# Final expert combine and second layer norm: the second gated expert sum moves to TensorE and PSUM, and the norm is re-pipelined

A Trainium2 kernel in raw Bass, reviewed for correctness before it was run.

## The reference

~~~python
import math
import jax, jax.numpy as jnp
from jax import lax
import numpy as np
D_MODEL = 1024
BATCH = 1
SEQ = 512
DEPTH = 1
DEC_BATCH = 8
DEC_SEQ = 4
PAST_LEN = 4096
PAGE_SIZE = 128
N_HEADS_M = 4
HEAD_DIM_M = 256
D_MLSTM = N_HEADS_M * HEAD_DIM_M
MLSTM_CHUNK = 64
POOL_WINDOWS = (2, 4, 8, 16)
N_POOL_GROUPS = 4
POOL_GROUP_DIM = 128
D_POOL = N_POOL_GROUPS * POOL_GROUP_DIM
POOL_BUF = 15
N_EXPERTS = 16
N_EXPERT_GROUPS = 4
EXPERTS_PER_GROUP = N_EXPERTS // N_EXPERT_GROUPS
TOP_K = 2
D_EXPERT = 512
N_IN = 4 * D_MLSTM + 2 * N_HEADS_M + D_POOL + 2 * D_MODEL
ALPHA = (2 * DEPTH) ** 0.25
BETA = (8 * DEPTH) ** -0.25
LN_EPS = 1e-5
kernel_name = "xlstm_pool_moe_hybrid_step"
def _layer_norm(x, g, b):
    xf = x.astype(jnp.float32)
    mu = jnp.mean(xf, -1, keepdims=True)
    var = jnp.mean(jnp.square(xf - mu), -1, keepdims=True)
    y = (xf - mu) * lax.rsqrt(var + LN_EPS) * g.astype(jnp.float32) + b.astype(jnp.float32)
    return y.astype(x.dtype)
def _mlstm_chunk(carry, inp):
    c_prev, n_prev, m_prev = carry
    q, k, v, li, lf = inp
    L = q.shape[2]
    b = jnp.cumsum(lf, axis=-1)
    causal = jnp.tril(jnp.ones((L, L), dtype=bool))
    d = jnp.where(causal, b[..., :, None] - b[..., None, :] + li[..., None, :], -jnp.inf)
    inter = b + m_prev[..., None]
    m_t = jnp.maximum(inter, jnp.max(d, -1))
    s_inter = jnp.exp(inter - m_t)
    qk = jnp.einsum('bhtd,bhsd->bhts', q, k) * jnp.exp(d - m_t[..., None])
    num = s_inter[..., None] * jnp.einsum('bhtd,bhde->bhte', q, c_prev) + jnp.einsum('bhts,bhse->bhte', qk, v)
    den = s_inter * jnp.einsum('bhtd,bhd->bht', q, n_prev) + jnp.sum(qk, -1)
    h = num / jnp.maximum(jnp.abs(den), jnp.exp(-m_t))[..., None]
    b_last = b[..., -1]
    d_last = b_last[..., None] - b + li
    inter_last = b_last + m_prev
    m_new = jnp.maximum(inter_last, jnp.max(d_last, -1))
    w_last = jnp.exp(d_last - m_new[..., None])
    s_last = jnp.exp(inter_last - m_new)
    c_new = s_last[..., None, None] * c_prev + jnp.einsum('bhs,bhsd,bhse->bhde', w_last, k, v)
    n_new = s_last[..., None] * n_prev + jnp.einsum('bhs,bhsd->bhd', w_last, k)
    return (c_new, n_new, m_new), h
def _to_chunks(a, n_chunks, chunk):
    a = jnp.moveaxis(a, 2, 1)
    a = a.reshape(a.shape[:2] + (n_chunks, chunk) + a.shape[3:])
    return jnp.moveaxis(a, 2, 0)
def _mlstm(q, k, v, li, lf, c0, n0, m0):
    B, T, H, _ = q.shape
    chunk = math.gcd(T, MLSTM_CHUNK)
    nc = T // chunk
    xs = (_to_chunks(q, nc, chunk), _to_chunks(k, nc, chunk), _to_chunks(v, nc, chunk),
          _to_chunks(li, nc, chunk), _to_chunks(lf, nc, chunk))
    (c1, n1, m1), h = lax.scan(_mlstm_chunk, (c0, n0, m0), xs)
    h = jnp.moveaxis(h, 0, 2).reshape(B, H, T, HEAD_DIM_M)
    return jnp.swapaxes(h, 1, 2), c1, n1, m1
def _causal_pool(u, buf, start):
    B, T, _ = u.shape
    ext = jnp.concatenate([buf.astype(jnp.float32), u.astype(jnp.float32)], axis=1)
    csum = jnp.concatenate([jnp.zeros((B, 1, D_POOL), jnp.float32), jnp.cumsum(ext, axis=1)], axis=1)
    uf = ext[:, POOL_BUF:]
    pos = start + jnp.arange(T)
    off = POOL_BUF + 1
    groups = []
    for g, w in enumerate(POOL_WINDOWS):
        sl = slice(g * POOL_GROUP_DIM, (g + 1) * POOL_GROUP_DIM)
        wsum = csum[:, off:off + T, sl] - csum[:, off - w:off - w + T, sl]
        cnt = jnp.minimum(pos + 1, w).astype(jnp.float32)
        groups.append(wsum / cnt[None, :, None] - uf[..., sl])
    return jnp.concatenate(groups, axis=-1), ext[:, -POOL_BUF:]
def _moe(x, w_router, b_router, w_e_gate, w_e_up, w_e_down):
    B, T, D = x.shape
    xt = x.reshape(B * T, D)
    probs = jax.nn.softmax((xt @ w_router).astype(jnp.float32) + b_router.astype(jnp.float32), axis=-1)
    gscore = jnp.sum(lax.top_k(probs.reshape(-1, N_EXPERT_GROUPS, EXPERTS_PER_GROUP), TOP_K)[0], -1)
    gsel = jnp.argmax(gscore, axis=-1)
    in_group = (jnp.arange(N_EXPERTS) // EXPERTS_PER_GROUP)[None, :] == gsel[:, None]
    vals, idx = lax.top_k(jnp.where(in_group, probs, -1.0), TOP_K)
    wts = vals / jnp.sum(vals, -1, keepdims=True)
    gate = jnp.sum(jax.nn.one_hot(idx, N_EXPERTS, dtype=jnp.float32) * wts[..., None], axis=1)
    h = jax.nn.silu(jnp.einsum('nd,edf->nef', xt, w_e_gate)) * jnp.einsum('nd,edf->nef', xt, w_e_up)
    h = h * gate[..., None].astype(h.dtype)
    return jnp.einsum('nef,efd->nd', h, w_e_down).reshape(B, T, D)
def _layer(x, c0, n0, m0, buf, start, w_in, b_gate, hn_gain, w_pool, pool_scale, w_proj_a, w_proj_b,
           w_out, ln1_g, ln1_b, ln2_g, ln2_b, w_router, b_router, w_e_gate, w_e_up, w_e_down):
    B, T, _ = x.shape
    f32 = jnp.float32
    z = x @ w_in
    cuts = [D_MLSTM, 2 * D_MLSTM, 3 * D_MLSTM, 4 * D_MLSTM, 4 * D_MLSTM + N_HEADS_M,
            4 * D_MLSTM + 2 * N_HEADS_M, 4 * D_MLSTM + 2 * N_HEADS_M + D_POOL,
            4 * D_MLSTM + 2 * N_HEADS_M + D_POOL + D_MODEL]
    q, k, v, o, gi, gf, u, ga, gb = jnp.split(z, cuts, axis=-1)
    q = q.astype(f32).reshape(B, T, N_HEADS_M, HEAD_DIM_M)
    k = k.astype(f32).reshape(B, T, N_HEADS_M, HEAD_DIM_M) * HEAD_DIM_M ** -0.5
    v = v.astype(f32).reshape(B, T, N_HEADS_M, HEAD_DIM_M)
    li = gi.astype(f32) + b_gate[:N_HEADS_M].astype(f32)
    lf = jax.nn.log_sigmoid(gf.astype(f32) + b_gate[N_HEADS_M:].astype(f32))
    h, c1, n1, m1 = _mlstm(q, k, v, li, lf, c0.astype(f32), n0.astype(f32), m0.astype(f32))
    mu = jnp.mean(h, -1, keepdims=True)
    var = jnp.mean(jnp.square(h - mu), -1, keepdims=True)
    h = (h - mu) * lax.rsqrt(var + LN_EPS) * hn_gain.astype(f32)
    y_a = (jax.nn.sigmoid(o) * h.reshape(B, T, D_MLSTM).astype(x.dtype)) @ w_proj_a
    pooled, buf_new = _causal_pool(u, buf, start)
    pooled = jnp.einsum('btgc,gce->btge', pooled.reshape(B, T, N_POOL_GROUPS, POOL_GROUP_DIM).astype(x.dtype), w_pool)
    y_b = (pooled.reshape(B, T, D_POOL) * pool_scale) @ w_proj_b
    mix = jax.nn.sigmoid(ga) * y_a + jax.nn.sigmoid(gb) * y_b
    x = _layer_norm(ALPHA * x + mix @ w_out, ln1_g, ln1_b)
    x = _layer_norm(ALPHA * x + _moe(x, w_router, b_router, w_e_gate, w_e_up, w_e_down), ln2_g, ln2_b)
    return x, c1, n1, m1, buf_new
def _trunk(x, c_all, n_all, m_all, buf_all, start, w_in, b_gate, hn_gain, w_pool, pool_scale, w_proj_a,
           w_proj_b, w_out, ln1_g, ln1_b, ln2_g, ln2_b, w_router, b_router, w_e_gate, w_e_up, w_e_down):
    cs, ns, ms, bs = [], [], [], []
    for l in range(DEPTH):
        x, c1, n1, m1, b1 = _layer(x, c_all[l], n_all[l], m_all[l], buf_all[l], start, w_in[l], b_gate[l],
                                   hn_gain[l], w_pool[l], pool_scale[l], w_proj_a[l], w_proj_b[l], w_out[l],
                                   ln1_g[l], ln1_b[l], ln2_g[l], ln2_b[l], w_router, b_router,
                                   w_e_gate[l], w_e_up[l], w_e_down[l])
        cs.append(c1)
        ns.append(n1)
        ms.append(m1)
        bs.append(b1)
    return x, jnp.stack(cs), jnp.stack(ns), jnp.stack(ms), jnp.stack(bs)
def setup_inputs(seed: int = 0) -> dict:
    key = jax.random.key(seed)
    ks = jax.random.split(key, 24)
    nrm = jax.random.normal
    H, dh = N_HEADS_M, HEAD_DIM_M
    forget_bias = jnp.linspace(3.0, 6.0, H)[None, :] + 0.1 * nrm(ks[7], (DEPTH, H))
    input_bias = 0.1 * nrm(ks[8], (DEPTH, H))
    return {
        "x_prompt": nrm(ks[0], (BATCH, SEQ, D_MODEL), jnp.float32),
        "x_sample": nrm(ks[1], (DEC_BATCH, DEC_SEQ, D_MODEL), jnp.float32),
        "state_C": nrm(ks[2], (DEPTH, DEC_BATCH, H, dh, dh), jnp.float32) * dh ** -0.5,
        "state_n": 0.5 * nrm(ks[3], (DEPTH, DEC_BATCH, H, dh), jnp.float32),
        "state_m": 0.5 * nrm(ks[4], (DEPTH, DEC_BATCH, H), jnp.float32),
        "state_pool": nrm(ks[5], (DEPTH, DEC_BATCH, POOL_BUF, D_POOL), jnp.float32),
        "w_in": nrm(ks[6], (DEPTH, D_MODEL, N_IN), jnp.float32) * D_MODEL ** -0.5,
        "b_gate": jnp.concatenate([input_bias, forget_bias], axis=-1).astype(jnp.float32),
        "hn_gain": 1.0 + 0.02 * nrm(ks[9], (DEPTH, H, dh), jnp.float32),
        "w_pool": nrm(ks[10], (DEPTH, N_POOL_GROUPS, POOL_GROUP_DIM, POOL_GROUP_DIM), jnp.float32) * POOL_GROUP_DIM ** -0.5,
        "pool_scale": 1.0 + 0.1 * nrm(ks[11], (DEPTH, D_POOL), jnp.float32),
        "w_proj_a": nrm(ks[12], (DEPTH, D_MLSTM, D_MODEL), jnp.float32) * D_MLSTM ** -0.5,
        "w_proj_b": nrm(ks[13], (DEPTH, D_POOL, D_MODEL), jnp.float32) * D_POOL ** -0.5,
        "w_out": nrm(ks[14], (DEPTH, D_MODEL, D_MODEL), jnp.float32) * (BETA * D_MODEL ** -0.5),
        "ln1_g": 1.0 + 0.02 * nrm(ks[15], (DEPTH, D_MODEL), jnp.float32),
        "ln1_b": 0.02 * nrm(ks[16], (DEPTH, D_MODEL), jnp.float32),
        "ln2_g": 1.0 + 0.02 * nrm(ks[17], (DEPTH, D_MODEL), jnp.float32),
        "ln2_b": 0.02 * nrm(ks[18], (DEPTH, D_MODEL), jnp.float32),
        "w_router": nrm(ks[19], (D_MODEL, N_EXPERTS), jnp.float32) * D_MODEL ** -0.5,
        "b_router": 0.01 * nrm(ks[20], (N_EXPERTS,), jnp.float32),
        "w_e_gate": nrm(ks[21], (DEPTH, N_EXPERTS, D_MODEL, D_EXPERT), jnp.float32) * D_MODEL ** -0.5,
        "w_e_up": nrm(ks[22], (DEPTH, N_EXPERTS, D_MODEL, D_EXPERT), jnp.float32) * D_MODEL ** -0.5,
        "w_e_down": nrm(ks[23], (DEPTH, N_EXPERTS, D_EXPERT, D_MODEL), jnp.float32) * (BETA * D_EXPERT ** -0.5),
    }
def reference(x_prompt, x_sample, state_C, state_n, state_m, state_pool, w_in, b_gate, hn_gain, w_pool,
              pool_scale, w_proj_a, w_proj_b, w_out, ln1_g, ln1_b, ln2_g, ln2_b, w_router, b_router,
              w_e_gate, w_e_up, w_e_down):
    f32 = jnp.float32
    bp = x_prompt.shape[0]
    c0 = jnp.zeros((DEPTH, bp, N_HEADS_M, HEAD_DIM_M, HEAD_DIM_M), f32)
    n0 = jnp.zeros((DEPTH, bp, N_HEADS_M, HEAD_DIM_M), f32)
    m0 = jnp.zeros((DEPTH, bp, N_HEADS_M), f32)
    buf0 = jnp.zeros((DEPTH, bp, POOL_BUF, D_POOL), f32)
    y_prompt, c_p, n_p, m_p, pool_p = _trunk(
        x_prompt, c0, n0, m0, buf0, 0, w_in, b_gate, hn_gain, w_pool, pool_scale, w_proj_a, w_proj_b,
        w_out, ln1_g, ln1_b, ln2_g, ln2_b, w_router, b_router, w_e_gate, w_e_up, w_e_down)
    y_sample, c_s, n_s, m_s, pool_s = _trunk(
        x_sample, state_C, state_n, state_m, state_pool, PAST_LEN, w_in, b_gate, hn_gain, w_pool, pool_scale,
        w_proj_a, w_proj_b, w_out, ln1_g, ln1_b, ln2_g, ln2_b, w_router, b_router, w_e_gate, w_e_up, w_e_down)
    return (y_prompt, y_sample,
            c_p.astype(state_C.dtype), n_p.astype(state_n.dtype), m_p.astype(state_m.dtype), pool_p.astype(state_pool.dtype),
            c_s.astype(state_C.dtype), n_s.astype(state_n.dtype), m_s.astype(state_m.dtype), pool_s.astype(state_pool.dtype))
_drawn_inputs = setup_inputs
def setup_inputs(seed=0):
    import zlib
    import numpy as np
    out = dict(_drawn_inputs(seed))
    spreads = {}
    factors = {}
    for name, (base, spread) in spreads.items():
        noise = np.random.default_rng([zlib.crc32(name.encode()), seed]).standard_normal(out[name].shape)
        drawn = base * np.exp(spread * noise) if base else spread * noise
        out[name] = __import__('jax').numpy.asarray(drawn.astype(out[name].dtype))
    for name, factor in factors.items():
        out[name] = (out[name] * factor).astype(out[name].dtype)
    return out
~~~

## The kernel before

This version passed the check below.

Parts that the change does not touch are left out, as marked.

~~~python
from contextlib import ExitStack
import concourse.bass as bass
from concourse import mybir
ALU = mybir.AluOpType
ACT = mybir.ActivationFunctionType
F32 = mybir.dt.float32
F32R = mybir.dt.float32r
BF16 = mybir.dt.bfloat16
I32 = mybir.dt.int32
U32 = mybir.dt.uint32
AX = mybir.AxisListType
P = 128
DM = 1024
SEQ, DB, DT = 512, 8, 4
NS = DB * DT
N = SEQ + NS
PT = SEQ // P
NT = PT + 1
HALF = N // 2
H, DH = 4, 256
NG, GD, BUF = 4, 128, 15
NE, EG, DE = 16, 4, 512
KT = DM // P
VW = DH + 2
ALPHA = 2.0 ** 0.25
EPS = 1e-5
FAR = -1e30
EXT = BUF + SEQ + DB * (BUF + DT)
XTRA = 8
ROWS = [P] * PT + [NS]
CONST = {}
# ... lines 32 to 39 left out
CW = _const_columns()
C_O, C_U, C_O3, C_GA0, C_PB, C_PA0, C_MIX, C_WO, C_MOE = 12, 15, 17, 18, 20, 22, 23, 32, 36
RAW_SLOTS, SPLIT_SLOTS, MOE_SLOTS, EXPERT_SLOTS = 3, 3, 6, 4
CHUNK = 2048
# ... lines 44 to 60 left out
Z = _wide_order()
J_WO = Z["WO", 0]
T_COL, T_SIL, T_N, T_HEAD, T_POOL, T_PREV, T_POUT, T_NOUT, T_LOGIT, T_POS = (
    0, 1, 2, 3, 51, 52, 53, 54, 55, 56)
T_PER_HEAD = 12
OH_FIRST = (0, 4, 10, NE)
H_PER_HEAD = 18
S_ROWS = NS // 4
class Steps:
# ... lines 70 to 77 left out
    def loop(self, turn, per):
        self.base, self.count, self.per, self.turn = self.base + self.count, 0, per, turn
    def end(self, turns):
        assert self.count == self.per, (self.count, self.per)
        self.base, self.count, self.per, self.turn = self.base + self.per * turns, 0, 0, 0
def build(nc, consts, x_prompt, x_sample, state_C, state_n, state_m, state_pool, w_in, b_gate, hn_gain, w_pool,
# ... lines 84 to 88 left out
    def sem(name):
        sems[name] = ctx.enter_context(nc.semaphore(name))
        return sems[name]
    x1_rows = nc.dram_tensor("x1_rows", [N, DM], F32).ap()
    y_slots = nc.dram_tensor("y_slots", [(NE + XTRA) * P, DM], F32).ap()
# ... lines 94 to 96 left out
    WIDTH = {F32: 4, F32R: 4, BF16: 2, I32: 4, U32: 4}
# ... lines 98 to 108 left out
    def region(nbytes):
        start = cursor[0]
        cursor[0] += nbytes
        return start
    def lay(start, end, *items):
        out = []
        for name, shape, dt in items:
# ... lines 116 to 119 left out
    cst = keep("cst", [P, CW])
    def const(name, rows=P):
        a, w = CONST[name]
        return cst[0:rows, a:a + w]
# ... lines 124 to 158 left out
    XW = KT * N + 96
# ... lines 160 to 165 left out
    XT_END, HT_END = r_xt + 2 * XW * 4, r1
# ... lines 167 to 188 left out
    pool_s = place("pool_s", [DB * BUF, NG * GD], F32, r_sg + 3 * N * 4)
    r_pool = r_moe
    r_mx = r_pool + 19584
    ext, pt = lay(r_pool, r_mx, ("ext", [P, NG, EXT], F32), ("pt", [P, NG, N], F32))
    sa, sbb = lay(r_mx, end, ("sa", [P, NG, EXT], F32), ("sbb", [P, NG - 1, EXT], F32))
    pbh = place("pbh", [P, NG, N], F32R, r_mx)
    pbl = place("pbl", [P, NG, N], F32R, r_mx + size([P, NG, EXT]))
    (po,) = lay(r_mx + size([P, NG, EXT]) + size([P, NG, N]), end, ("po", [P, NG, (DB + 1) * BUF], F32))
    (yb,) = lay(r_pool, r_mx, ("yb", [P, KT, N], F32))
    (mxl,) = lay(r_pool, r_mx, ("mxl", [P, XW], F32R))
    (mxh,) = lay(r_mx, end, ("mxh", [P, XW], F32R))
    (mxs,) = lay(r_pool + XW * 4, r_mx, ("mxs", [P, KT, NS], F32))
    x1, lng, lnb = lay(r_xt, XT_END, ("x1", [P, NT, DM], F32), ("lng", [P, DM], F32), ("lnb", [P, DM], F32))
    after_ln = r_xt + NT * DM * 4 + 2 * DM * 4
    hth, htl = lay(after_ln, XT_END, ("hth", [P, 4, P], F32R), ("htl", [P, 4, P], F32R))
    raw2 = place("raw2", [P, MOE_SLOTS, CHUNK], F32, r_ht)
    assert r_ht + MOE_SLOTS * CHUNK * 4 <= r_moe
    at_route = at_raw + 2 * CHUNK * 4
    x1t = [place(f"x1t{i}", [P, KT, P], F32, at_route + i * DM * 4) for i in range(2)]
    onehot, s1, selb = lay(at_route, at_route + CHUNK * 4, ("onehot", [P, NT, 6, P], BF16), ("s1", [P, NT, NE], F32),
                           ("selb", [P, NT, NE], BF16))
    rsm, rk, before_b, ones_b, gates_ab, dest_f, dx, cnt_v, ovf, incl, obase, zero16, idx_f, ovx, tok_bf, dest_i, idx_i, idx_c, ctl = lay(
        after_ln + 2 * size([P, 4, P]), XT_END, ("rsm", [P, 6, NT * EG], F32), ("rk", [P, NT, NE], F32),
        ("before_b", [P, P], BF16), ("ones_b", [P, P], BF16), ("gates_ab", [P, 2, NT], F32), ("dest_f", [P, 2, NT], F32),
        ("dx", [P, 2, NT], F32), ("cnt_v", [P, NE], F32), ("ovf", [P, NE], F32), ("incl", [P, NE], F32),
        ("obase", [P, NE], F32), ("zero16", [P, NE], F32), ("idx_f", [P, 2 * NE], F32), ("ovx", [P, XTRA, NE], F32),
        ("tok_bf", [P, NT * 2], BF16), ("dest_i", [P, 2, NT], I32), ("idx_i", [P, NE], I32), ("idx_c", [P, 1], I32),
        ("ctl", [P, XTRA + 1], I32))
    xg0, xg1, xgh0, xgh1, xgl0, xgl1, gs, hs, ys0, ys1, oh2 = lay(
        r_moe, end, ("xg0", [P, DM], F32), ("xg1", [P, DM], F32), ("xgh0", [P, KT, P], F32R),
        ("xgh1", [P, KT, P], F32R), ("xgl0", [P, KT, P], F32R), ("xgl1", [P, KT, P], F32R), ("gs", [P, DE], F32),
        ("hs", [P, DE], F32), ("ys0", [P, DM], F32), ("ys1", [P, DM], F32), ("oh2", [P, 2, NT, P], BF16))
    lg, pr, tmp_r, sel, gate, pos = lay(
        r_moe + 9 * DM * 4 + 2 * NT * P * 2, end,
        *[(n, [P, NT, NE], F32) for n in ("lg", "pr", "tmp_r", "sel", "gate", "pos")])
    dest = lg
    xg, xgh, xgl, ys = (xg0, xg1), (xgh0, xgh1), (xgl0, xgl1), (ys0, ys1)
    last_hi = place("last_hi", [P, CHUNK], F32R, at_raw)
    last_lo = place("last_lo", [P, CHUNK], F32R, at_raw + CHUNK * 4)
    def expert_slot(n):
        s = n % EXPERT_SLOTS
        return (split_hi[:, s, :], split_lo[:, s, :]) if s < SPLIT_SLOTS else (last_hi[:], last_lo[:])
    ya_rows = place("ya_rows", [P, PT, DM], F32, at_hi)
    ya_last = place("ya_last", [P, DM], F32, at_lo)
    ya = [ya_rows[:, i, :] for i in range(PT)] + [ya_last[:]]
    (ybk,) = lay(r_moe, end, ("ybk", [P, NT, DM], F32))
    yb_ = [ybk[:, i, :] for i in range(NT)]
    psum = ctx.enter_context(nc.psum_tensor("psum", [P, 8, 512], F32))
    def wide(j):
        return psum[:, 2 * (j % 2):2 * (j % 2) + 2, :]
    def narrow(j):
        return psum[:, 4 + j % 2, :]
    def halves(j):
        return wide(j)[:, :, 0:HALF]
    id_in, cst_in, par_in, gate_in, wg_in, nn_in, spn_in, wp_in, x1in, ln_in, wr_in = (
        sem(n) for n in (
            "id_in", "cst_in", "par_in", "gate_in", "wg_in", "nn_in", "spn_in", "wp_in", "x1in", "ln_in", "wr_in"))
    x_in = [sem(f"x_in{i}") for i in range(NT)]
    raw_in = [sem(f"raw_in{i}") for i in range(RAW_SLOTS)]
    raw2_in = [sem(f"raw2_in{i}") for i in range(MOE_SLOTS)]
    c_in, c_out, cp_out, outs, m_out, n_out, pool_out = (
        sem(n) for n in ("c_in", "c_out", "cp_out", "outs", "m_out", "n_out", "pool_out"))
    w_hi, w_lo = sem("w_hi"), sem("w_lo")
    z_done, t_done, h_done = sem("z_done"), sem("t_done"), sem("h_done")
    z_free = [sem("z_free0"), sem("z_free1")]
    t_free = [sem("t_free0"), sem("t_free1")]
    h_free = [sem(f"h_free{i}") for i in range(4)]
    x_hi_ok, wgh_ok, wgl_ok, wgz_ok = (sem(n) for n in ("x_hi_ok", "wgh_ok", "wgl_ok", "wgz_ok"))
    dve, act, pool = sem("dve_step"), sem("act_step"), sem("pool_step")
    gate_m, gate_l, row_ok, em_ok, rows_dve = (
        sem(n) for n in ("gate_m", "gate_l", "row_ok", "em_ok", "rows_dve"))
    ready = sem("ready")
    diag_ok, e_ok, n_ok, qm_ok, var_ok, rstd_ok, hn_ok, c_upd, cp_ok, = (
        sem(n) for n in ("diag_ok", "e_ok", "n_ok", "qm_ok", "var_ok", "rstd_ok", "hn_ok", "c_upd", "cp_ok",
                         ))
    pt_ok, po_ok, pbh_ok, hg_ok, gh_ok, gl_ok, = (
        sem(n) for n in ("pt_ok", "po_ok", "pbh_ok", "hg_ok", "gh_ok",
                         "gl_ok", ))
    mt2_ok, mix_ok, mxh_ok, mxl_ok = (
        sem(n) for n in ("mt2_ok", "mix_ok", "mxh_ok", "mxl_ok"))
    lv_ok, lr_ok, x1_out, x1_ok = (sem(n) for n in ("lv_ok", "lr_ok", "x1_out", "x1_ok"))
    sh_ok, se_ok, sel_ok, slot_ok, oh_ok, ix_done, idx_ok, xa_ok, bf_ok = (
        sem(n) for n in ("sh_ok", "se_ok", "sel_ok", "slot_ok", "oh_ok", "ix_done", "idx_ok", "xa_ok", "bf_ok"))
    xt_done, xgh_ok, xgl_ok, w_used, sig_ok, hs_ok, hi_done, hth_ok, htl_ok, ya_ok, yd_ok, y_out = (
        sem(n) for n in ("xt_done", "xgh_ok", "xgl_ok", "w_used", "sig_ok", "hs_ok", "hi_done", "hth_ok",
                         "htl_ok", "ya_ok", "yd_ok", "y_out"))
    g_in = [sem("g_in0"), sem("g_in1")]
    ys_out = [sem("ys_out0"), sem("ys_out1")]
    oh2_ok, ix2_done, ix2_ok, held_ok = (sem(n) for n in ("oh2_ok", "ix2_done", "ix2_ok", "held_ok"))
    y15_out, last_out = sem("y15_out"), sem("last_out")
    ya_in = [sem(f"ya_in{i}") for i in range(NT)]
    yb_in = [sem(f"yb_in{i}") for i in range(NT)]
    xal_ok, dve_tail = sem("xal_ok"), sem("dve_tail")
    fin_ok, v2_ok, r2_ok = (sem(n) for n in ("fin_ok", "v2_ok", "r2_ok"))
    def z_room(eng, j):
        if j >= 2:
            eng.wait_ge(z_free[j % 2], j // 2)
    def z_evacuated(eng, j):
        eng.wait_ge(z_free[j % 2], j // 2 + 1)
    def t_room(eng, j):
        if j >= 2:
            eng.wait_ge(t_free[j % 2], j // 2)
    def t_evacuated(eng, j):
        eng.wait_ge(t_free[j % 2], j // 2 + 1)
    def state_bank(n):
        return (6, 7, 4, 5)[n if n < 2 else (n - 2) % 4]
    def states_before(h, n):
        q = n if n < 2 else (n - 2) % 4
        return (5 * h + (0 if n < 2 else 1 + (n - 2) // 4)) if q < 2 else 4 * h + (n - 2) // 4
    def state_free(n):
        return h_free[n if n < 2 else (n - 2) % 4]
    def h_room(eng, h, n):
        if states_before(h, n):
            eng.wait_ge(state_free(n), states_before(h, n))
    def h_evac(eng, h, n):
        eng.wait_ge(state_free(n), states_before(h, n) + 1)
    def chunk_end(c):
        if c < C_O:
            return Z[(("Q", c // 3, 1), ("K", c // 3, 1), ("W", c // 3))[c % 3]]
        if c < C_U:
            return Z["O", 2 * (c - C_O) + 1]
# ... lines 310 to 335 left out
    def dense_split_lo(eng, c):
        eng.wait_ge(w_hi, c + 1)
        slot = c % SPLIT_SLOTS
        nc.vector.tensor_tensor(split_lo[:, slot, :], raw[:, c % RAW_SLOTS, :], split_hi[:, slot, :].bitcast(F32),
                                ALU.subtract).then_inc(w_lo, 1)
    def product3(out, a_hi, a_lo, b_hi, b_lo, first, last):
        nc.tensor.matmul(out, a_lo, b_hi, start=first, stop=False)
# ... lines 343 to 348 left out
    PB_AT = [0, 512, 896, 1152]
    block = ctx.enter_context(nc.Block())
    @block.sync
    def _(sp):
# ... lines 353 to 438 left out
        for i in range(PT):
            sp.dma_start(x1[:, i, :], x_prompt[0, i * P:(i + 1) * P, :]).then_inc(x1in, 16)
        sp.dma_start(x1[0:NS, PT, :], x_sample.rearrange("b t d -> (b t) d")).then_inc(x1in, 16)
        sp.dma_start(lng[:], ln1_g[0].partition_broadcast(P)).then_inc(ln_in, 16)
        sp.dma_start(lnb[:], ln1_b[0].partition_broadcast(P)).then_inc(ln_in, 16)
        def expert_chunk(slot, n_wait, wt, e, half):
# ... lines 445 to 459 left out
        def store_rows():
            for i in range(NT):
                sp.wait_ge(x1_ok, i + 1)
                r = ROWS[i]
                sp.dma_start(x1_rows[i * P:i * P + r, :], x1[0:r, i, :]).then_inc(x1_out, 16)
        store_rows()
        sp.wait_ge(x1_out, 16 * NT)
        sp.dma_start(lng[:], ln2_g[0].partition_broadcast(P)).then_inc(ln_in, 16)
        sp.dma_start(lnb[:], ln2_b[0].partition_broadcast(P)).then_inc(ln_in, 16)
        sp.wait_ge(g_in[0], 16)
# ... lines 470 to 492 left out
        for i in range(NT):
            r = ROWS[i]
            sp.wait_ge(fin_ok, i + 1)
            dst = y_prompt[0, i * P:(i + 1) * P, :] if i < PT else y_sample.rearrange("b t d -> (b t) d")
            sp.dma_start(dst, x1[0:r, i, :]).then_inc(outs, 16)
        sp.wait_ge(outs, 16 * NT)
        sp.wait_ge(pool_out, 32)
# ... lines 500 to 504 left out
    def _(pl):
# ... lines 506 to 520 left out
        for b in range(0, XTRA, 4):
            pl.dma_start(y_slots[(NE + b) * P:(NE + b + 4) * P, :].rearrange("(b p) d -> p b d", p=P),
                         x_hi[:, 0:4 * DM].bitcast(F32).rearrange("p (b d) -> p b d", b=4)).then_inc(y_out, 16)
        pl.dma_start(y_slots[(NE - 1) * P:NE * P, :], x_hi[:, 0:DM].bitcast(F32)).then_inc(y15_out, 16)
        for h in range(H):
            pl.wait_ge(var_ok, h + 1)
# ... lines 527 to 578 left out
        def gather_rows(a, buf, i):
            r = ROWS[i]
            idx = bass.IndirectOffsetOnAxis(ap=dest_i[0:r, a, i:i + 1].bitcast(U32), axis=0)
            pl.indirect_dma_start(buf[i][0:r], None, y_slots, idx).then_inc((ya_in, yb_in)[a][i], 16)
        pl.wait_ge(ys_out[0], 16 * NE // 2)
        pl.wait_ge(ys_out[1], 16 * (NE // 2 - 1))
# ... lines 585 to 596 left out
    def _(ac):
# ... lines 598 to 622 left out
        def key(h, c):
# ... lines 624 to 626 left out
            nc.scalar.activation(kt[:, c, N:].rearrange("p (g n) -> p g n", g=3),
                                 halves(j)[:, 1, SEQ - HALF:].unsqueeze(1).to_broadcast([P, 3, NS]), ACT.Copy,
                                 scale=DH ** -0.5).then_inc(z_free[j % 2], 1)
        def sample_values(h):
            j = Z["W", h]
# ... lines 632 to 638 left out
        ac.wait_ge(row_ok, 1)
        nc.scalar.activation(em[:], mt[:], ACT.Exp, scale=-1.0).then_inc(em_ok, 1)
        nc.scalar.activation(w_r[:], w_r[:], ACT.Exp).then_inc(em_ok, 1)
        nc.scalar.activation(sil[:], sil[:], ACT.Exp).then_inc(em_ok, 1)
# ... lines 643 to 675 left out
        def prompt_state(h):
            if h:
                ac.wait_ge(cp_out, 16 * h)
            for dt in range(2):
                ac.wait_ge(h_done, H_PER_HEAD * h + dt + 1)
                nc.scalar.copy(cp[:, dt, :], psum[:, state_bank(dt), 0:VW]).then_inc(state_free(dt), 1)
        def gate_sig(ct):
            j, s = Z["O", ct], o_gate[ct]
# ... lines 684 to 760 left out
        for g in range(NG):
            j = Z["P", g]
            ac.wait_ge(z_done, j + 1)
            nc.scalar.activation(two(pbh[:, g, :]), halves(j), ACT.Copy, scale=pscale[:, g:g + 1]).then_inc(pbh_ok, 1)
        for ct in range(KT):
            j = Z["PB", ct]
# ... lines 767 to 804 left out
        for i in range(NT):
            r = ROWS[i]
            nc.scalar.mul(x1[0:r, i, :], x1[0:r, i, :], ALPHA).then_inc(xal_ok, 1)
        def split_x(e):
            nc.scalar.copy(xgh[e % 2][:], wide(0).rearrange("p b (q t) -> p (b q) t", q=4)).then_inc(xgh_ok, 1)
        def split_h():
            nc.scalar.copy(hth[:], psum[:, 6, :].rearrange("p (q t) -> p q t", q=4)).then_inc(hth_ok, 1)
        def gate_sigmoid():
            nc.scalar.activation(gs[:], psum[:, 2, :], ACT.Sigmoid).then_inc(sig_ok, 1)
        def store_half(e):
            nc.scalar.copy(ys[e % 2][:, 0:512], psum[:, 4, :]).then_inc(ya_ok, 1)
        ac.wait_ge(xt_done, 1)
        split_x(0)
# ... lines 818 to 826 left out
        split_h()
        def turn(e, odd, last=False, y_used=None):
            n0 = 10 if odd else 16
            more = 16 * e - (16 if odd else 32)
# ... lines 831 to 844 left out
            ac.wait_ge(hi_done, e + 1)
            split_h()
        turn(1, True)
        turn(2, False)
        with ac.Fori(1, NE // 2 - 1) as t:
            turn(2 * t + 1, True, y_used=(ys_out[0], 16 * t))
            turn(2 * t + 2, False, y_used=(ys_out[1], 16 * t))
        turn(NE - 1, True, True, y_used=(ys_out[0], 16 * (NE // 2 - 1)))
        ac.wait_ge(w_used, 6 * NE)
        ac.wait_ge(ys_out[1], 16 * (NE // 2 - 1))
        store_half(1)
        extra = ac.value_load(ctl[0:1, XTRA:XTRA + 1], min_val=0, max_val=XTRA)
        with ac.If(extra > 0):
            with ac.Fori(0, XTRA) as j:
                ac.wait_ge(xt_done, j + (NE + 1))
                split_x(0)
                for m in range(6):
                    expert_hi(m, w_used, 6 * j + (96 if m < 4 else 93 + m), 16 * j + 256)
                    if m == 3:
                        ac.wait_ge(w_used, 6 * j + 98)
                        gate_sigmoid()
                ac.wait_ge(hi_done, j + (NE + 1))
                split_h()
                ac.wait_ge(w_used, 6 * j + 102)
                store_half(0)
            ac.nop()
        ac.nop()
    @block.vector
    def _(ve_):
        v = nc.vector
        st = Steps(dve)
        def step(ins):
            ve_.wait_ge(dve, st.mark(ins))
        def bc(ap, axis, shape):
            return ap.unsqueeze(axis).to_broadcast(shape)
        v.memset(x_hi[:, KT * N:].bitcast(F32), 0.0)
        v.memset(x_lo[:, KT * N:].bitcast(F32), 0.0)
        v.memset(col[:], 0.0)
        v.memset(hmv[:], 0.0)
        v.memset(mt[:, 0:SEQ], 0.0)
        for i in range(NT):
            r, j = ROWS[i], Z["X", i]
            ve_.wait_ge(x_hi_ok, i + 1)
            dst = lambda t: t[:, 0:KT * N].rearrange("p (k t) -> p k t", k=KT)[:, :, i * P:i * P + r]
            src = wide(j).rearrange("p b (q t) -> p (b q) t", q=4)[:, :, 0:r]
            v.tensor_tensor(dst(x_lo), src, dst(x_hi).bitcast(F32), ALU.subtract).then_inc(z_free[j % 2], 1)
        ve_.wait_ge(wgh_ok, 1)
        for q in range(2):
            last = v.tensor_tensor(wg_lo[:, :, 32 * q:32 * q + H], wg_raw[:, :, q * H:(q + 1) * H],
                                   wg_hi[:, :, 32 * q:32 * q + H].bitcast(F32), ALU.subtract)
        last.then_inc(wgl_ok, 1)
        v.memset(ve[:, :, DH:DH + 1], 1.0)
        v.memset(ve[:, :, DH + 1:VW], 0.0)
        v.memset(cb[:, :, :, DH + 1:VW], 0.0)
        dense_split_lo(ve_, 0)
# ... lines 900 to 910 left out
        ve_.wait_ge(gate_l, 1)
        step(v.scalar_tensor_tensor(lf[:], lf[:], 0.0, m_r[:], ALU.min, ALU.subtract))
        samp = lambda row: row[:, SEQ:N].rearrange("p (b t) -> p b t", b=DB)
        v.tensor_tensor_scan(bcum[:, 0:SEQ], lf[:, 0:SEQ], mt[:, 0:SEQ], 0.0, ALU.add, ALU.add)
        step(v.tensor_copy(samp(bcum)[:, :, 0:1], samp(lf)[:, :, 0:1]))
        for k in range(1, DT):
            step(v.tensor_tensor(samp(bcum)[:, :, k:k + 1], samp(bcum)[:, :, k - 1:k], samp(lf)[:, :, k:k + 1], ALU.add))
        step(v.tensor_tensor(g_r[:], li[:], bcum[:], ALU.subtract))
        v.tensor_tensor_scan(m_r[:, 0:SEQ], g_r[:, 0:SEQ], g_r[:, 0:SEQ], 0.0, ALU.max, ALU.max)
        mp = m_prev[:].unsqueeze(2)
# ... lines 921 to 930 left out
        v.tensor_tensor(sil[:, 0:NS].rearrange("p (b t) -> p b t", b=DB), mp.to_broadcast([H, DB, DT]), samp(m_r),
                        ALU.subtract)
        v.tensor_tensor(sil[:, NS:NS + DB].unsqueeze(2), mp, m_last, ALU.subtract).then_inc(row_ok, 1)
        dense_split_lo(ve_, 2)
        dense_split_lo(ve_, 3)
# ... lines 936 to 951 left out
        for h in range(H):
            v.tensor_tensor(smk[:, h], bc(sb40[:, h, 0:NS], 1, [P, DB, NS]),
                            const("seq_of").rearrange("p (b t) -> p b t", b=DB), ALU.mult).then_inc(ready, 1)
        ve_.wait_ge(par_in, 48)
        ve_.wait_ge(ready, H)
# ... lines 957 to 968 left out
        def gate_low(ct):
            ve_.wait_ge(gh_ok, ct + 1)
            v.tensor_tensor(gl[:, ct, :], o_gate[ct][:], gh[:, ct, :].bitcast(F32), ALU.subtract).then_inc(gl_ok, 1)
        def decay_start(h):
            c = ch[h % 2]
# ... lines 974 to 1034 left out
        def states(h, first, end_):
            for n in range(first, end_):
                b, c = 2 * ((n - 2) % 4) + (n - 2) // 8, (n - 2) // 4 % 2
                ve_.wait_ge(h_done, H_PER_HEAD * h + n + 1)
                v.scalar_tensor_tensor(cb[:, b, c, :], cb[:, b, c, :], ch[h % 2][:, 17 + b:18 + b],
                                       psum[:, state_bank(n), 0:VW], ALU.mult, ALU.add).then_inc(state_free(n), 1)
        def norm(h):
            ve_.wait_ge(rstd_ok, h + 1)
# ... lines 1043 to 1148 left out
        for g in range(NG):
            j = Z["P", g]
            ve_.wait_ge(pbh_ok, g + 1)
            v.scalar_tensor_tensor(two(pbl[:, g, :]), halves(j), pscale[:, g:g + 1], two(pbh[:, g, :]).bitcast(F32),
                                   ALU.mult, ALU.subtract).then_inc(z_free[j % 2], 1)
        dense_split_lo(ve_, C_MIX)
        dense_split_lo(ve_, C_MIX + 1)
# ... lines 1156 to 1158 left out
        def mix(t):
# ... lines 1160 to 1168 left out
            for c in range(2):
                ve_.wait_ge(mxh_ok, 2 * t + c + 1)
                at = slice((2 * t + c) * N, (2 * t + c + 1) * N)
                v.tensor_tensor(mxl[:, at], sg[c][:], mxh[:, at].bitcast(F32), ALU.subtract).then_inc(mxl_ok, 1)
        mix(0)
        dense_split_lo(ve_, C_MIX + 2)
# ... lines 1175 to 1180 left out
        def moe_split_lo(n, hi_count):
            ve_.wait_ge(w_hi, hi_count)
            hi, lo = expert_slot(n)
            v.tensor_tensor(lo, raw2[:, n % MOE_SLOTS, :], hi.bitcast(F32), ALU.subtract).then_inc(w_lo, 1)
        v.tensor_copy(before_b[:], const("before"))
        v.tensor_copy(ones_b[:], const("ones"))
# ... lines 1187 to 1193 left out
        def row_stats(i, var_sem):
# ... lines 1195 to 1198 left out
            step(v.bn_aggr(hmv[0:r, i, :], lst[0:r, i].rearrange("p q s -> p (q s)")))
            v.tensor_scalar(hve[0:r, i:i + 1], hmv[0:r, i, 1:2], EPS, None, ALU.add).then_inc(var_sem, 1)
        step(v.memset(lg[:], 0.0))
        ve_.wait_ge(ln_in, 32)
# ... lines 1203 to 1229 left out
        step(v.tensor_reduce(mx, lg[:], AX.X, ALU.max))
        v.tensor_tensor(lg[:], lg[:], bc(mx, 2, [P, NT, NE]), ALU.subtract).then_inc(sh_ok, 1)
        ve_.wait_ge(se_ok, 1)
        def rank(out, tmp, val, groups):
# ... lines 1234 to 1253 left out
        step(v.tensor_tensor(by4(sel), by4(sel), bc(gtm, 2, [P, NT * EG, 4]), ALU.mult))
        v.tensor_tensor(selb[:], sel[:], bc(const("valid"), 2, [P, NT, NE]), ALU.mult).then_inc(sel_ok, 1)
        ve_.wait_ge(sel_ok, 1)
        step(v.tensor_tensor(sel[:], sel[:], bc(const("valid"), 2, [P, NT, NE]), ALU.mult))
# ... lines 1258 to 1318 left out
        def x_low(e):
            v.tensor_tensor(xgl[e % 2][:], wide(0).rearrange("p b (q t) -> p (b q) t", q=4),
                            xgh[e % 2][:].bitcast(F32), ALU.subtract).then_inc(xgl_ok, 1)
        def silu(done):
            ve_.wait_ge(sig_ok, done + 1)
            ve_.wait_ge(dve, st.mark(v.tensor_tensor(gs[:], psum[:, 2, :], gs[:], ALU.mult)))
        def times_up():
            v.tensor_tensor(hs[:], psum[:, 3, :], gs[:], ALU.mult).then_inc(hs_ok, 1)
        def h_low():
            v.tensor_tensor(htl[:], psum[:, 6, :].rearrange("p (q t) -> p q t", q=4), hth[:].bitcast(F32),
                            ALU.subtract).then_inc(htl_ok, 1)
        def store_half(e):
            v.tensor_copy(ys[e % 2][:, 512:DM], psum[:, 5, :]).then_inc(yd_ok, 1)
        ve_.wait_ge(xgh_ok, 1)
        x_low(0)
# ... lines 1334 to 1344 left out
        slots_of(1)
        def turn(e, odd, last=False, y_used=None):
            n0 = 8 if odd else 14
            for j in range(6):
# ... lines 1349 to 1370 left out
        with ve_.Fori(1, NE // 2 - 1) as t:
            st.loop(t - 1, 2)
            turn(2 * t + 1, True, y_used=(ys_out[0], 16 * t))
            turn(2 * t + 2, False, y_used=(ys_out[1], 16 * t))
            st.end(NE // 2 - 2)
        turn(NE - 1, True, True, y_used=(ys_out[0], 16 * (NE // 2 - 1)))
        ve_.wait_ge(w_used, 6 * NE)
        ve_.wait_ge(ys_out[1], 16 * (NE // 2 - 1))
        store_half(1)
        extra = ve_.value_load(ctl[0:1, XTRA:XTRA + 1], min_val=0, max_val=XTRA)
        with ve_.If(extra > 0):
            with ve_.Fori(0, XTRA) as j:
                st.loop(j, 5)
                bx = rsx[:, 0:1]
                step(v.tensor_copy(bx, const("block")[:, bass.ds(j, 1)]))
                step(v.tensor_scalar(bx, bx, float(P), float(NE * P), ALU.mult, ALU.add))
                step(v.tensor_scalar(dx[:], dest_f[:], bx, None, ALU.subtract))
                for a in range(2):
                    last = v.tensor_tensor(oh2[:, a], bc(const("slot"), 1, [P, NT, P]), bc(dx[:, a, :], 2, [P, NT, P]),
                                           ALU.is_equal)
                last.then_inc(oh2_ok, 1)
                ve_.wait_ge(ix2_done, j + 1)
                step(v.tensor_copy(idx_f[:, 0:2], psum[:, 7, 0:2]))
                v.scalar_tensor_tensor(idx_c[:], idx_f[:, 1:2], float(P), idx_f[:, 0:1], ALU.mult, ALU.add
                                       ).then_inc(ix2_ok, 1)
                ve_.wait_ge(xgh_ok, j + (NE + 1))
                x_low(0)
                for m in range(6):
                    moe_split_lo(m, 6 * j + (C_MOE + 97 + m))
                    if m == 3:
                        silu(j + NE)
                        ve_.wait_ge(w_used, 6 * j + 100)
                        times_up()
                        ve_.wait_ge(hth_ok, j + (NE + 1))
                        h_low()
                ve_.wait_ge(w_used, 6 * j + 102)
                store_half(0)
                st.end(XTRA)
            ve_.nop()
        ve_.nop()
        tail = Steps(dve_tail)
        def step2(ins):
            ve_.wait_ge(dve_tail, tail.mark(ins))
        def combine(i, a):
            r = ROWS[i]
            ve_.wait_ge((ya_in, yb_in)[a][i], 16)
            return v.scalar_tensor_tensor(x1[0:r, i, :], (ya, yb_)[a][i][0:r], gates_ab[0:r, a, i:i + 1], x1[0:r, i, :],
                                          ALU.mult, ALU.add)
        for i in range(NT):
            ve_.wait_ge(xal_ok, i + 1)
            last = combine(i, 0)
        step2(last)
        ve_.wait_ge(ln_in, 64)
        def stats(i):
            r = ROWS[i]
            step2(combine(i, 1))
            for q in range(2):
                last = v.bn_stats(lst[0:r, i, q, :], x1[0:r, i, 512 * q:512 * q + 512])
            step2(last)
            step2(v.bn_aggr(hmv[0:r, i, :], lst[0:r, i].rearrange("p q s -> p (q s)")))
            v.tensor_scalar(hve[0:r, i:i + 1], hmv[0:r, i, 1:2], EPS, None, ALU.add).then_inc(v2_ok, 1)
        def normal(i):
            r = ROWS[i]
            step2(v.scalar_tensor_tensor(x1[0:r, i, :], x1[0:r, i, :], hmv[0:r, i, 0:1], lng[0:r, :], ALU.subtract,
                                         ALU.mult))
            ve_.wait_ge(r2_ok, i + 1)
            v.scalar_tensor_tensor(x1[0:r, i, :], x1[0:r, i, :], hrs[0:r, i:i + 1], lnb[0:r, :], ALU.mult, ALU.add
                                   ).then_inc(fin_ok, 1)
        for i in range(NT):
            stats(i)
            normal(i)
    @block.tensor
    def _(pe):
        mm = nc.tensor.matmul
        ident = const("ident")
        def chunk(c, k, a, n, kk=KT):
            slot, w = c % SPLIT_SLOTS, CHUNK // kk
            at = slice(k * w + a, k * w + a + n)
            if c == C_WO + 3:
                return last_hi[:, at], last_lo[:, at]
            return split_hi[:, slot, at], split_lo[:, slot, at]
        pe.wait_ge(id_in, 16)
        for i in range(NT):
            r, j = ROWS[i], Z["X", i]
            pe.wait_ge(x_in[i], 16)
            z_room(pe, j)
            out = wide(j).rearrange("p b (q t) -> p (b q) t", q=4)
            for k in range(KT):
                last = nc.tensor.transpose(out[:, k, 0:r], xn[0:r, i, whole(k)], ident[0:r, 0:r])
            last.then_inc(z_done, 1)
        z_evacuated(pe, Z["X", 3])
        z_evacuated(pe, Z["X", 4])
        pe.wait_ge(wgl_ok, 1)
        j = Z["G",]
        z_room(pe, j)
        for a in range(2):
            for k in range(KT):
# ... lines 1468 to 1660 left out
        pe.wait_ge(c_upd, H)
        nc.tensor.transpose(narrow(T_NOUT)[0:72, 0:P], ncols[:], ident).then_inc(t_done, 1)
        project(*gate_unit(7), x_hi, x_lo)
        for q in range(4):
# ... lines 1665 to 1748 left out
        for k in range(1, NT + 1):
            mm(out[:, k * NE:(NT + 1) * NE], ones_b[:], chosen[:, 0:(NT + 1 - k) * NE], start=k == 1, stop=False)
        mm(out[:, NE:NT * NE], before_b[:], chosen[:, NE:NT * NE], start=False, stop=True).then_inc(t_done, 1)
        def rows_of(g):
            pe.wait_ge(oh_ok, g + 1)
# ... lines 1754 to 1797 left out
        hidden_in()
        def turn(e, odd, n0, next_rows, first=False):
            pe.wait_ge(xgl_ok, e + 1)
            for j in range(4):
# ... lines 1802 to 1814 left out
            hidden_in()
        turn(1, True, 4, (g_in[0], 32), first=True)
        rows_of(1)
        turn(2, False, 10, (g_in[1], 32))
        rows_of(2)
        turn(3, True, 16, (g_in[0], 48))
        with pe.Fori(2, NE // 2 - 1) as t:
            turn(2 * t, False, 10, (g_in[1], 16 * t + 16))
            turn(2 * t + 1, True, 16, (g_in[0], 16 * t + 32))
        turn(NE - 2, False, 10, (g_in[1], 16 * (NE // 2)))
        turn(NE - 1, True, 16, None)
        pe.wait_ge(htl_ok, NE)
        pe.wait_ge(yd_ok, NE - 1)
        pe.wait_ge(ya_ok, NE - 1)
        for j in range(2):
            pe.wait_ge(w_lo, C_MOE + 95 + j)
            down(94 + j, j)
        extra = pe.value_load(ctl[0:1, XTRA:XTRA + 1], min_val=0, max_val=XTRA)
        with pe.If(extra > 0):
            with pe.Fori(0, XTRA) as j:
                pe.wait_ge(oh2_ok, j + 1)
                for a in range(2):
                    for i in range(NT):
                        last = mm(psum[:, 7, 0:2], oh2[:, a, i, :], tok_bf[:, 2 * i:2 * i + 2],
                                  start=a == 0 and i == 0, stop=a == 1 and i == NT - 1)
                last.then_inc(ix2_done, 1)
                pe.wait_ge(g_in[0], 16 * j + 16 * (NE // 2 + 1))
                rows_in(0)
                pe.wait_ge(xgl_ok, j + (NE + 1))
                for m in range(4):
                    pe.wait_ge(w_lo, 6 * j + (C_MOE + 97 + m))
                    up(0, m, 2 + m // 2, m % 2)
                pe.wait_ge(hs_ok, j + (NE + 1))
                hidden_in()
                pe.wait_ge(htl_ok, j + (NE + 1))
                pe.wait_ge(yd_ok, j + NE)
                pe.wait_ge(ya_ok, j + NE)
                for m in range(4, 6):
                    pe.wait_ge(w_lo, 6 * j + (C_MOE + 97 + m))
                    down(m, m - 4)
            pe.nop()
        pe.nop()
_INS = ["x_prompt", "x_sample", "state_C", "state_n", "state_m", "state_pool", "w_in", "b_gate", "hn_gain", "w_pool",
        "pool_scale", "w_proj_a", "w_proj_b", "w_out", "ln1_g", "ln1_b", "ln2_g", "ln2_b", "w_router", "b_router",
        "w_e_gate", "w_e_up", "w_e_down"]
_OUTS = [(1, SEQ, DM), (DB, DT, DM), (1, 1, H, DH, DH), (1, 1, H, DH), (1, 1, H), (1, 1, BUF, NG * GD),
         (1, DB, H, DH, DH), (1, DB, H, DH), (1, DB, H), (1, DB, BUF, NG * GD)]
def _constants():
    import numpy as np
    c = np.zeros((P, CW), np.float32)
    p, f = np.arange(P)[:, None], np.arange(P)[None, :]
    def put(name, value):
        a, w = CONST[name]
        c[:, a:a + w] = np.broadcast_to(value, (P, w))
    s = np.arange(NS)[None, :]
    put("ident", p == f)
    put("causal", np.where(p <= f, 0.0, FAR))
    put("causal_s", np.where((p // DT == s // DT) & (p <= s), 0.0, FAR))
    put("seq_of", (np.arange(DB)[:, None] == np.arange(NS)[None, :] // DT).reshape(1, -1))
    put("head_sel", (p == np.arange(H * P)[None, :] // P))
    put("tok_seq", (p // DT == np.arange(DB)[None, :]))
    put("first16", np.concatenate([1.0 / np.minimum(np.arange(16) + 1, 2 << g) for g in range(NG)])[None, :])
    put("before", p < f)
    put("ones", 1.0)
    put("slot", f)
    put("tokid", np.stack([np.broadcast_to(p, (P, NT)), np.broadcast_to(np.arange(NT)[None, :], (P, NT))],
                          2).reshape(P, -1))
    put("expert", np.arange(NE)[None, :])
    put("valid", np.arange(NT)[None, :] * P + p < N)
    put("block", np.arange(XTRA)[None, :])
    put("half", -0.5)
    return c
def kernel(**inputs):
# ... lines 1888 to 1890 left out
    from concourse.bass_utils import run_bass_kernel_spmd as _run
    nc = _bacc.Bacc("TRN2", target_bir_lowering=False, num_devices=1)
    arrays, args = {}, []
    for name, a in [("consts", _constants())] + [(n, _np.ascontiguousarray(inputs[n])) for n in _INS]:
        arrays[f"in_{name}_dram"] = a
        args.append(nc.dram_tensor(f"in_{name}_dram", a.shape, _mybir.dt.from_np(a.dtype), kind="ExternalInput").ap())
    for i, shape in enumerate(_OUTS):
        args.append(nc.dram_tensor(f"out_{i}_dram", shape, F32, kind="ExternalOutput").ap())
# ... lines 1899 to 1902 left out
~~~

## The change

The last stage adds two gated expert rows to the scaled residual and then layer-normalises the result. This version leaves the first gated add on VectorE. TensorE does the second by accumulating identity × `x1` and a diagonal matrix of second gates × the gathered `yb` rows in PSUM. ScalarE builds the diagonals, and VectorE takes the row statistics and the centred product straight from PSUM. The statistics of tile i+1 are issued before the last step of tile i, so that the wait for the reciprocal deviation is hidden.

~~~diff
--- before.py
+++ after.py
@@ -230,13 +230,15 @@
         return (split_hi[:, s, :], split_lo[:, s, :]) if s < SPLIT_SLOTS else (last_hi[:], last_lo[:])
     ya_rows = place("ya_rows", [P, PT, DM], F32, at_hi)
     ya_last = place("ya_last", [P, DM], F32, at_lo)
     ya = [ya_rows[:, i, :] for i in range(PT)] + [ya_last[:]]
-    (ybk,) = lay(r_moe, end, ("ybk", [P, NT, DM], F32))
+    ybk, diag = lay(r_moe, end, ("ybk", [P, NT, DM], F32), ("diag", [P, NT, P], F32))
     yb_ = [ybk[:, i, :] for i in range(NT)]
     psum = ctx.enter_context(nc.psum_tensor("psum", [P, 8, 512], F32))
     def wide(j):
         return psum[:, 2 * (j % 2):2 * (j % 2) + 2, :]
+    def summed(i):
+        return psum[:, 2 * (i % PT):2 * (i % PT) + 2, :]
     def narrow(j):
         return psum[:, 4 + j % 2, :]
     def halves(j):
         return wide(j)[:, :, 0:HALF]
@@ -278,8 +280,9 @@
     y15_out, last_out = sem("y15_out"), sem("last_out")
     ya_in = [sem(f"ya_in{i}") for i in range(NT)]
     yb_in = [sem(f"yb_in{i}") for i in range(NT)]
     xal_ok, dve_tail = sem("xal_ok"), sem("dve_tail")
+    dg_ok, xa2_ok, pc_ok, pf_ok = (sem(n) for n in ("dg_ok", "xa2_ok", "pc_ok", "pf_ok"))
     fin_ok, v2_ok, r2_ok = (sem(n) for n in ("fin_ok", "v2_ok", "r2_ok"))
     def z_room(eng, j):
         if j >= 2:
             eng.wait_ge(z_free[j % 2], j // 2)
@@ -868,8 +871,12 @@
                 ac.wait_ge(w_used, 6 * j + 102)
                 store_half(0)
             ac.nop()
         ac.nop()
+        for i in range(NT):
+            r = ROWS[i]
+            nc.scalar.activation(diag[0:r, i, 0:r], const("ident", r)[:, 0:r], ACT.Copy, scale=gates_ab[0:r, 1, i:i + 1]
+                                 ).then_inc(dg_ok, 1)
     @block.vector
     def _(ve_):
         v = nc.vector
         st = Steps(dve)
@@ -1410,35 +1417,38 @@
         ve_.nop()
         tail = Steps(dve_tail)
         def step2(ins):
             ve_.wait_ge(dve_tail, tail.mark(ins))
-        def combine(i, a):
+        for i in range(NT):
             r = ROWS[i]
-            ve_.wait_ge((ya_in, yb_in)[a][i], 16)
-            return v.scalar_tensor_tensor(x1[0:r, i, :], (ya, yb_)[a][i][0:r], gates_ab[0:r, a, i:i + 1], x1[0:r, i, :],
-                                          ALU.mult, ALU.add)
-        for i in range(NT):
             ve_.wait_ge(xal_ok, i + 1)
-            last = combine(i, 0)
-        step2(last)
+            ve_.wait_ge(ya_in[i], 16)
+            v.scalar_tensor_tensor(x1[0:r, i, :], ya[i][0:r], gates_ab[0:r, 0, i:i + 1], x1[0:r, i, :], ALU.mult, ALU.add
+                                   ).then_inc(xa2_ok, 1)
         ve_.wait_ge(ln_in, 64)
         def stats(i):
             r = ROWS[i]
-            step2(combine(i, 1))
+            ve_.wait_ge(pc_ok, i + 1)
             for q in range(2):
-                last = v.bn_stats(lst[0:r, i, q, :], x1[0:r, i, 512 * q:512 * q + 512])
+                last = v.bn_stats(lst[0:r, i, q, :], summed(i)[0:r, q, :])
             step2(last)
             step2(v.bn_aggr(hmv[0:r, i, :], lst[0:r, i].rearrange("p q s -> p (q s)")))
             v.tensor_scalar(hve[0:r, i:i + 1], hmv[0:r, i, 1:2], EPS, None, ALU.add).then_inc(v2_ok, 1)
+        def centred(i):
+            r = ROWS[i]
+            v.scalar_tensor_tensor(x1[0:r, i, :], summed(i)[0:r].rearrange("p b n -> p (b n)"), hmv[0:r, i, 0:1],
+                                   lng[0:r, :], ALU.subtract, ALU.mult).then_inc(pf_ok, 1)
         def normal(i):
             r = ROWS[i]
-            step2(v.scalar_tensor_tensor(x1[0:r, i, :], x1[0:r, i, :], hmv[0:r, i, 0:1], lng[0:r, :], ALU.subtract,
-                                         ALU.mult))
+            ve_.wait_ge(pf_ok, i + 1)
             ve_.wait_ge(r2_ok, i + 1)
             v.scalar_tensor_tensor(x1[0:r, i, :], x1[0:r, i, :], hrs[0:r, i:i + 1], lnb[0:r, :], ALU.mult, ALU.add
                                    ).then_inc(fin_ok, 1)
+        stats(0)
         for i in range(NT):
-            stats(i)
+            centred(i)
+            if i < NT - 1:
+                stats(i + 1)
             normal(i)
     @block.tensor
     def _(pe):
         mm = nc.tensor.matmul
@@ -1853,8 +1863,30 @@
                     pe.wait_ge(w_lo, 6 * j + (C_MOE + 97 + m))
                     down(m, m - 4)
             pe.nop()
         pe.nop()
+        def sum_start(i):
+            r = ROWS[i]
+            pe.wait_ge(xa2_ok, i + 1)
+            if i >= PT:
+                pe.wait_ge(pf_ok, i - PT + 1)
+            for q in range(2):
+                mm(summed(i)[0:r, q, :], ident[0:r, 0:r], x1[0:r, i, q * 512:q * 512 + 512], start=True, stop=False)
+        def sum_end(i):
+            r = ROWS[i]
+            pe.wait_ge(dg_ok, i + 1)
+            pe.wait_ge(yb_in[i], 16)
+            for q in range(2):
+                last = mm(summed(i)[0:r, q, :], diag[0:r, i, 0:r], yb_[i][0:r, q * 512:q * 512 + 512], start=False,
+                          stop=True)
+            last.then_inc(pc_ok, 1)
+        pe.wait_ge(dg_ok, 1)
+        for i in range(PT):
+            sum_start(i)
+        for i in range(PT):
+            sum_end(i)
+        sum_start(PT)
+        sum_end(PT)
 _INS = ["x_prompt", "x_sample", "state_C", "state_n", "state_m", "state_pool", "w_in", "b_gate", "hn_gain", "w_pool",
         "pool_scale", "w_proj_a", "w_proj_b", "w_out", "ln1_g", "ln1_b", "ln2_g", "ln2_b", "w_router", "b_router",
         "w_e_gate", "w_e_up", "w_e_down"]
 _OUTS = [(1, SEQ, DM), (DB, DT, DM), (1, 1, H, DH, DH), (1, 1, H, DH), (1, 1, H), (1, 1, BUF, NG * GD),
~~~

## The check

The check is the build for the chip, then a run in the instruction-level simulator with its race detector on. The run must end, and the outputs must be finite and agree with the reference within bounds. The ways it can end:

A. it passes
B. a data race: two accesses to the same memory (SBUF, PSUM or DRAM) that nothing orders, a PSUM bank conflict among them
C. a semaphore race: a wait that different increments can meet, or an increment or clear that is not ordered with a wait and can change what the wait sees
D. deadlock or hang: instructions wait on each other for ever, whether the build finds the cycle, the simulator stops, or the run times out
E. NaN or inf turns up in an output or on the way
F. wrong values: finite, but they differ from the reference by more than the check allows
G. a read of memory that was never written or still holds another tile's data, or an access out of bounds
H. the build refuses the kernel: no space, an operand or instruction that the hardware rules do not allow, or a check of the builder such as low-precision accumulation
I. the chip stops the program with an error

## The review, before the run

**SBUF placement of `diag`.** This place is the easiest to get wrong. `ybk` takes 5·1024·4 = 20480 bytes from `r_moe`, so `diag` covers bytes 20480 to 23040. In the expert layout six 4096-byte tiles come first, and that range falls inside `xgl1` (20480 to 24576).
- The last reader of `xgl1` is PE, in the up products of expert 15.
- ScalarE passes `ac.wait_ge(w_used, 6 * NE)` before it reaches the diagonal code, so all 96 chunks are done by then.
- The overflow branch uses only `x_low(0)` and `split_x(0)`, which touch parity 0.
- The `yb` gathers end at 20480. `po` starts near 39168. No overlap is found.

**Inputs of `diag`.** `gates_ab` is produced on VectorE during routing. ScalarE reads it after `w_used` has reached 96, which depends on VectorE's `hs_ok` and `w_lo` for expert 15, so the write is ordered. The identity has been resident since the first transposes. `ACT.Copy` with a per-partition scale is already used for `pbh`. Only `[0:r, i, 0:r]` is written, and only that is read.

**PSUM reuse on entry.** `summed(0..3)` covers all eight banks, which earlier held expert data.
- ScalarE's last PSUM reads precede its first `dg_ok`, and PE waits `pe.wait_ge(dg_ok, 1)`.
- VectorE's last PSUM reads precede `xa2_ok`, which `sum_start` waits for.
- Neither engine touches PSUM again before `pc_ok`.

**PSUM reuse inside the tail.** Tile 4 returns to banks 0 and 1. `pe.wait_ge(pf_ok, i - PT + 1)` is a wait for 1, which is `centred(0)`, the last reader of those banks. Meanwhile VectorE reads banks 2 to 7.

**Accumulation.** Each 512-column output is one bank, opened with `start=True` and closed with `start=False, stop=True`. The Trainium skill's PSUM page says that a starting matmul clears bits over its own bank and written quadrants. Eight groups open in eight different banks therefore do not disturb each other. The 32-row tile touches quadrant 0 only, and only rows 0 to 31 are read.

**`x1` in place.** ScalarE scales it (`xal_ok`), VectorE adds the first expert (`xa2_ok`) and PE reads it. `centred(i)` overwrites it only after `stats(i)` has waited `pc_ok` ≥ i+1, a signal on the second closing matmul. `normal(i)` waits `pf_ok` and `r2_ok`, and the store waits `fin_ok`.

**Counts.** `xa2_ok`, `dg_ok`, `pc_ok` and `pf_ok` each rise to 5 from a single in-order engine. Every wait is at most 5. `step2` still numbers its own increments.

**Deadlock.** PE closes tiles 0 to 3 before it needs `pf_ok` 1. `centred(0)` needs only `pc_ok` 1 and the statistics. `normal(i)` needs the deviation of tile i, whose `v2_ok` has already been signalled. VectorE still consumes all `ya` rows before `stats(0)`, as before. No cycle is found.

**Shapes and operand rules.**
- `summed(i)[0:r].rearrange("p b n -> p (b n)")` gives 1024 contiguous values, matching `lng` and `x1`.
- `centred` has one PSUM tensor input, within the limit of one stated on the same page.
- Both matmul operands are fp32, K = M = r and N = 512.

**Statistics storage.** `lst`, `hmv` and `hve` have separate entries per tile, so issuing `stats(i + 1)` early overwrites nothing that tile i needs.

**Numerics.** Identity times `x1` plus one nonzero product per output is the former sum in fp32. Off-diagonal zeros would spread a NaN, but every gathered row belongs to a real token and is finite. Routing is already fixed, so rounding cannot change a choice.

**Least trust.** The elided allocation lines could already use the name `diag`, since a semaphore `diag_ok` exists. The elided Pool code for `r2_ok` is also unseen; it must work one column at a time, which the waits on `r2_ok` imply. Four more semaphores bring the visible total to about 131, of the 256 on the core, of which some are reserved.

Chances: A 86, B 4, C 1, D 2, E 1, F 2, G 1, H 3, I 0.

Forecast: A

## The result

The version passed the check. It also gave the right result on a Trainium2 chip.

## An earlier try

An earlier version of this change failed with a data race:

~~~text
PsumBankConflict: PSUM bank conflict (core 0): PE WRITE(psum) and the earlier Activation READ(psum) both use PSUM bank 4, partitions 0-31, and nothing orders them: the earlier instruction is Activation instruction #395 and engine PE is only synchronized with Activation instructions through #394. Two engines may not access one 2048-byte PSUM bank within the same 32-partition quadrant at the same time, reads included and whether or not their bytes overlap (here partitions 0-127 on Activation and 0-127 on PE): the bank is one single-ported RAM per partition and the hardware does not arbitrate. On trn2 the NEFF runs to completion and NRT reports TRAINIUM_NC_ERROR_TYPE_PSUM_COLLISION (NRT_EXEC_COMPLETED_WITH_ERR, code 1004), a colliding read can return corrupted data and a colliding Activation or DVE write is mostly dropped; measured for every pairing of a PE write, an Activation read or write and a DVE read or write in one block, clean across quadrants and across banks. Order the two with a semaphore wait, or put them on different banks. (neuron-cc's scheduler fences such pairs, in a pass concourse does not run; Tile serializes the accesses to each PSUM bank.)
[cut]
~~~

From that version to this one:

~~~diff
--- before.py
+++ after.py
@@ -1873,18 +1873,19 @@
                 mm(summed(i)[0:r, q, :], ident[0:r, 0:r], x1[0:r, i, q * 512:q * 512 + 512], start=True, stop=False)
         def sum_end(i):
             r = ROWS[i]
             pe.wait_ge(dg_ok, i + 1)
             pe.wait_ge(yb_in[i], 16)
             for q in range(2):
                 last = mm(summed(i)[0:r, q, :], diag[0:r, i, 0:r], yb_[i][0:r, q * 512:q * 512 + 512], start=False,
                           stop=True)
             last.then_inc(pc_ok, 1)
+        pe.wait_ge(dg_ok, 1)
         for i in range(PT):
             sum_start(i)
         for i in range(PT):
             sum_end(i)
         sum_start(PT)
         sum_end(PT)
 _INS = ["x_prompt", "x_sample", "state_C", "state_n", "state_m", "state_pool", "w_in", "b_gate", "hn_gain", "w_pool",
         "pool_scale", "w_proj_a", "w_proj_b", "w_out", "ln1_g", "ln1_b", "ln2_g", "ln2_b", "w_router", "b_router",
         "w_e_gate", "w_e_up", "w_e_down"]
~~~

## Which parts matter

Each of these was run through the same check:

- the change without its part at lines 1414 to 1428 (from `def combine(i, a):`) of the kernel before: read memory that it had not written, or went out of bounds ("RuntimeError: Attempt to read data for psum tensor psum (id: 1) accessed memory that's partially uninitialized")
- the change without its part at lines 1439 to 1857 (from `for i in range(NT):`) of the kernel before: deadlocked ("DeadlockException: Deadlock detected! / simulate(): machine quiescent with 11 timeline(s) still parked — deadlock: /   core 0 I-2965: parked on SemWait { wait: SyncWait { sync_type: semaphore, id: 226, ant_name: Some("pc_ok"), wait_mode: sem_ge_imm, wait_value: Some(1), wait_reg: None }, receive_overhead_ns: 7 }")

## Why

**Entry to the tail's PSUM.** `summed(i)` covers banks 0 to 7 for tiles 0 to 3, and the expert stage used those banks just before. ScalarE's last read on the main path is `store_half(1)`, which copies `psum[:, 4, :]`. TensorE's first tail write to bank 4 is `sum_start(2)`, since 2·(2 % 4) = 4.

The two are ordered by `pe.wait_ge(dg_ok, 1)`, placed ahead of the first `sum_start`. `dg_ok` is attached to ScalarE's diagonal activations, which follow all its expert copies in program order.

The earlier try decides this point. It lacked only that line and stopped with a conflict on "PSUM bank 4" between a "PE WRITE(psum)" and "the earlier Activation READ(psum)", with PE synchronised through #394 and the read at #395. `sum_end` already waited on `dg_ok`, but it runs behind four `sum_start` calls.

**Why `xa2_ok` was not enough.** VectorE raises it after `xal_ok` and `ya_in[i]`. ScalarE raises `xal_ok` before the expert turns. The visible waits before the gathers are `ys_out[0]` ≥ 128 and `ys_out[1]` ≥ 112. `store_half(1)` waits for that same 112, so the visible waits do not place the gathers after it. The Pool lines that follow are left out, but the tool message confirms that no other path closed the gap.

VectorE's own last expert read, of bank 5, does precede `xa2_ok` in its program order.

**Reading the sums.** `stats(i)` begins with `ve_.wait_ge(pc_ok, i + 1)`, and `pc_ok` is attached to the second closing matmul. `centred(i)` follows on the same engine.
- With lines 1414 to 1428 kept as they were, nothing raised `xa2_ok`, so TensorE could not start the sums. `centred` had no `pc_ok` wait ahead of it, and the run stopped on a read of "partially uninitialized" PSUM. The message does not name the bank or the tile.
- With lines 1439 to 1857 kept as they were, VectorE passes its `xa2_ok` loop and then reaches `stats(0)`. The increments that wait needs stand in TensorE's `sum_end`, which was absent. VectorE parked on `pc_ok` with `wait_value: Some(1)`: no instruction was left to raise it.

**Tile 4 back in banks 0 and 1.** `pe.wait_ge(pf_ok, i - PT + 1)` is a wait for 1, raised by `centred(0)`, the last reader of those banks. Without it TensorE could write while VectorE reads (not run). There is no cycle, because tiles 0 to 3 are closed before this wait.

**`x1` in place.** TensorE reads it after `xa2_ok`. `centred(i)` overwrites it only after `pc_ok` ≥ i+1. Moving `centred` ahead of that wait would break it (not run).

**Accumulation.** Each 512-column group fills its own bank, opened by `start=True` and closed with `start=False, stop=True`. The Trainium skill's PSUM page says that a first matmul clears bits over its bank and written quadrants, so groups open at once in separate banks do not disturb each other.

**`diag`.** It occupies bytes 20480 to 23040 past `r_moe`, inside the old `xgl1`. ScalarE writes it after `ac.wait_ge(w_used, 6 * NE)`, and `xgl1` has no reader after expert 15's up products.

**Not settled.** Nothing shows whether the checked data took the `extra > 0` branch, how close the values came to the bound, or whether the change saves time.

## On a chip

The result states that this version gave the right result on a Trainium2 chip. A chip run that ends without an error does not exclude a collision: the Trainium skill's PSUM page reports colliding reads near the edge of the overlap returning wrong data even without the error. A correct chip run therefore supports the order of bank accesses but does not prove it; the code's `dg_ok`, `xa2_ok`, `pc_ok` and `pf_ok` waits are what order them.

## The review in hindsight

The forecast was right. The step that decided it is "ScalarE's last PSUM reads precede its first `dg_ok`, and PE waits `pe.wait_ge(dg_ok, 1)`." That is the single line whose absence made the earlier try fail. The companion step for VectorE, through `xa2_ok`, also covers the other reader.

The real flaw is in the ranking. The review calls the SBUF placement of `diag` "the easiest to get wrong" and puts least trust in a possible name clash and in elided Pool code. The PSUM hand-over was the fragile place. The review did not say that the one wait is the only thing ordering ScalarE's bank 4 read before `sum_start(2)`, nor that the `dg_ok` wait in `sum_end` comes too late to help. Comparing the 112 that `store_half(1)` waits for with the 112 the Pool engine waits for before its gathers would have shown that `xa2_ok` does not visibly carry the order.

## What to carry to other kernels

When a new phase takes over PSUM banks, list the last access (read or write) of each bank on every other engine and find a wait for each that stands before the first write to that bank, not merely somewhere in the phase. A data-ready semaphore from one engine need not cover another engine's last read, and a wait in the closing step does not protect writes in the opening step. When a reader is moved from SBUF to PSUM, check that it also waits for the completion of the matmul that closes the sum; the runs with parts left out show an uninitialised read or a deadlock when the two halves do not match.
